# A change to a kernel

A Trainium2 kernel in raw Bass. Each change is traced through the code before it is run; then its result is given, and at the end why.

## The inputs

From the reference program:

~~~python
D_MODEL = 1024
BATCH = 1
SEQ = 512
DEPTH = 1
POOL_WIDTH = D_MODEL // 2
POOL_WINDOWS = (2, 4, 8, 16)
N_POOL_GROUPS = len(POOL_WINDOWS)
POOL_GROUP = POOL_WIDTH // N_POOL_GROUPS
N_HEADS = 8
HEAD_DIM = 64
ATTN_WIDTH = N_HEADS * HEAD_DIM
MOBA_BLOCK = 256
MOBA_TOPK = 3
Q_CHUNK = 32
D_FF = 4 * D_MODEL
N_BRANCHES = 2
IN_WIDTH = POOL_WIDTH + 3 * ATTN_WIDTH + N_BRANCHES * D_MODEL
EPS = 1e-6
NEG = -1e30
DEPTH_2 = 2
N_MIXERS = 2
N_DIFF_LAYERS = (DEPTH_2 + 1) // 2
N_SWA_LAYERS = DEPTH_2 // 2
DIFF_HEADS = 8
DIFF_HEAD_DIM = D_MODEL // DIFF_HEADS // 2
DIFF_Q_BLOCK = 128
SWA_Q_HEADS = 16
SWA_KV_HEADS = 4
SWA_GROUP = SWA_Q_HEADS // SWA_KV_HEADS
SWA_HEAD_DIM = D_MODEL // SWA_Q_HEADS
WINDOW = 128
SWA_BLOCK = WINDOW
ROPE_DIM = 64
ROPE_THETA = 10000.0
D_FF_2 = 2816
CONV_WIDTH = 3
PLE_DIM = 256
_drawn_inputs = setup_inputs
def setup_inputs(seed=0):
    out = dict(first_inputs(seed))
    for name, value in second_inputs(seed + 1).items():
        if name != "x":
            out[name + "_2"] = value
    return out
def setup_inputs(seed=0):
    import zlib
    import numpy as np
    out = dict(_drawn_inputs(seed))
    spreads = {}
    factors = {'norm_mix_pre': 3.202,
     'b_gate': 25.634,
     'pool_scale': 11.615,
     'norm_mix_post': 11.205,
     'norm_mlp_pre': 17.527,
     'norm_mlp_post': 13.638,
     'ple_norm_2': 52.101,
     'diff_lambda_2': 5.525,
     'diff_subln_2': 9.155,
     'swa_sinks_2': 29.904,
     'ffn_conv_b_2': 14.106,
     'attn_norm_2': 2.691,
     'ffn_norm_2': 5.331}
    for name, (base, spread) in spreads.items():
        noise = np.random.default_rng([zlib.crc32(name.encode()), seed]).standard_normal(out[name].shape)
        drawn = base * np.exp(spread * noise) if base else spread * noise
        out[name] = __import__('jax').numpy.asarray(drawn.astype(out[name].dtype))
    for name, factor in factors.items():
        out[name] = (out[name] * factor).astype(out[name].dtype)
    return out
~~~

## The kernel

This version passes the check below. Parts that the changes do not touch are left out, as marked.

~~~python
from contextlib import ExitStack
import numpy as np
import concourse.bass as bass
from concourse import mybir
F = mybir.dt.float32
R = mybir.dt.float32r
I32 = mybir.dt.int32
ACT = mybir.ActivationFunctionType
ALU = mybir.AluOpType
AX = mybir.AxisListType.X
S = 512
NC = 8
EPS = 1e-6
BIG = 3.0e38
NU = 6
LOOK = 4
NP = 3
# ... lines 18 to 36 left out
    def mark(self, key, by=1):
        self.n += by
        self.at[key] = self.n
        return self.sem, by
class Lane:
    def __init__(self, e):
        self.e, self.seen = e, {}
    def wait_ge(self, signal, key):
        value = 0 if isinstance(self.e, Count) else signal.at[key]
        if self.seen.get(signal.name, 0) < value:
            self.seen[signal.name] = value
            self.e.wait_ge(signal.sem, value)
class Count:
    def wait_ge(self, *a, **k):
        return self
# ... lines 52 to 54 left out
class Pool:
    def __init__(self, views):
        self.views, self.free = dict(enumerate(views)), [(i, ()) for i in range(len(views))]
    def get(self):
        assert self.free, "no buffer is free"
        i, events = self.free.pop(0)
        return i, self.views[i], tuple(events)
# ... lines 62 to 68 left out
    def take_back(self, first):
        gone = [x for x in self.free if x[0] >= first]
        self.free = [x for x in self.free if x[0] < first]
        assert len(gone) == len(self.views) - first
        for i, _ in gone:
            del self.views[i]
        return tuple(t for _, ts in gone for t in ts)
def program(nc, A, out):
    with ExitStack() as ctx:
        m = Machine(nc, ctx)
        units = Schedule(m, A, out, None).units
        table = Schedule(m, A, out, units).rows
# ... lines 81 to 92 left out
class Machine:
    def __init__(self, nc, ctx):
        def sb(name, shape, dt):
            return ctx.enter_context(nc.sbuf_tensor(name, shape, dt))
        self.ra = sb("ra", [128, 32, 2, S], R)
        self.h = sb("h", [128, NC, S], F)
        self.raw = sb("raw", [128, NP, 2, S], F)
        self.fa = sb("fa", [128, 8, S], F)
        self.tmp = sb("tmp", [128, NT, S], F)
        self.ssq = sb("ssq", [128, S], F)
        self.rb = sb("rb", [128, S], F)
        self.mask = sb("mask", [128, 642], F)
        self.rope = sb("rope", [128, 2, S], F)
        self.ident = sb("ident", [128, 128], F)
        self.ones = sb("ones", [128, 2], F)
        self.vec = sb("vec", [128, NV], F)
        self.sm = sb("sm", [128, 96], F)
        self.smi = sb("smi", [128, 4], I32)
        self.gbuf = sb("gbuf", [128, 4, S], F)
        self.cr = sb("cr", [128, S], F)[:, :]
        self.sr = sb("sr", [128, S], F)[:, :]
        self.banks = [ctx.enter_context(nc.psum_tensor(f"b{i}", [128, S], F)) for i in range(8)]
        self.parked = nc.dram_tensor("parked", (2, 128, NC, S), F, kind="Internal").ap()
# ... lines 116 to 119 left out
    def sig(self, name):
        return self.signals.setdefault(name, Signal(name))
    def hl(self, i):
        return self.ra[:, i, 0, :], self.ra[:, i, 1, :]
    def vc(self, name, i):
        return self.vec[:, V_COLS[name] + i:V_COLS[name] + i + 1]
STB = 7
# ... lines 127 to 133 left out
C2 = piece(TWO_PI - C1)
C3 = float(np.float32(TWO_PI - C1 - C2))
def sync_program(e, m, table):
    w = Lane(e)
    for n, (kind, a) in enumerate(table):
        if kind == "load":
            landed, dst, src, before = a
            for t in before:
# ... lines 142 to 151 stand in the diff
            e.dma_start(dst, src).then_inc(*parked.mark(n, 16))
        elif kind == "store":
            dst, src, scaled, stored = a
            w.wait_ge(*scaled)
            e.dma_start(dst, src).then_inc(*stored.mark(n, 16))
        elif kind == "stored":
            w.wait_ge(*a)
def gpsimd_program(e, m, table):
    w = Lane(e)
    w_high, w_low, low, els = (m.sig(k) for k in ("w_high", "w_low_p", "low_p", "elem_p"))
    for n, (kind, a) in enumerate(table):
        if kind == "constants":
            e.memset(m.ident[:, :], 0.0).then_inc(*els.mark((n, 0)))
            e.memset(m.ones[:, :], 1.0).then_inc(*els.mark((n, 1)))
# ... lines 166 to 173 stand in the diff
        elif kind == "rest" and a[4] == "p":
            dl, dh, src, rounded = a[:4]
            w.wait_ge(*rounded)
            e.tensor_tensor(dl, src, dh.bitcast(F), ALU.subtract).then_inc(*low.mark(n))
        elif kind == "sum_square" and a[3] == "p":
            q, squared, sum_ready = a[:3]
            w.wait_ge(*squared)
            w.wait_ge(*sum_ready)
            e.tensor_tensor(m.ssq[:, :], m.ssq[:, :], q, ALU.add).then_inc(*els.mark(n))
        elif kind == "rope" and a[6] == "p":
            sh, t1, sr = a[0], a[1], a[5]
            w.wait_ge(m.sig("rope_v"), (n, 0))
            w.wait_ge(*a[9])
            e.tensor_tensor(sh, sh, sr, ALU.mult).then_inc(*els.mark((n, 0)))
            w.wait_ge(m.sig("rope_v"), (n, 1))
            w.wait_ge(els, (n, 0))
            e.tensor_tensor(t1, t1, sh, ALU.add).then_inc(*els.mark(n))
        elif kind == "silu":
            z, y, conv = a
            w.wait_ge(m.sig("act"), n)
            e.tensor_tensor(y, y, z, ALU.mult).then_inc(*els.mark(n))
        elif kind == "normalize" and a[2] == "p":
            p, su, _, inverse = a
            w.wait_ge(*inverse)
            e.tensor_scalar(p, p, su, 1.0, ALU.mult, ALU.mult).then_inc(*els.mark(n))
def scalar_program(e, m, table):
    w = Lane(e)
    w_high, high, square, act, soft = (m.sig(k) for k in ("w_high", "high", "square", "act", "soft_a"))
    for n, (kind, a) in enumerate(table):
        if kind == "hold" and a[0] == "act":
            for t in a[1]:
                w.wait_ge(*t)
        elif kind == "warm":
# ... lines 207 to 213 stand in the diff
            e.activation(wh, src, ACT.Copy).then_inc(*w_high.mark(n))
        elif kind == "round":
            dst, src, made, free, scale = a
            for t in made + free:
                w.wait_ge(*t)
            if scale != 1.0:
                e.activation(src, src, ACT.Copy, scale=scale).then_inc(*high.mark((n, 0)))
                w.wait_ge(high, (n, 0))
# ... lines 222 to 238 left out
        elif kind == "copy_rb":
# ... lines 240 to 243 left out
            e.activation(m.rb[:, :], m.banks[STB][:, :], ACT.Copy).then_inc(*act.mark(n))
# ... lines 245 to 269 left out
        elif kind == "sigmoid":
            z, bias, made = a
            w.wait_ge(*made)
            if bias is None:
# ... lines 274 to 286 left out
        elif kind == "lambda":
            z, landed = a
            w.wait_ge(m.sig("stat_v"), (n, 1))
# ... lines 290 to 306 left out
def tensor_program(e, m, table):
    w = Lane(e)
    mm, score, turned, pv, stat = (m.sig(k) for k in ("mm", "score", "turned", "pv", "stat_t"))
    for n, (kind, a) in enumerate(table):
        if kind == "mm":
            (wh, wl), split_done, (xh, xl), x_ready, places, bank_free, start, stop = a
            for t in bank_free:
                w.wait_ge(*t)
            if split_done is not None:
# ... lines 316 to 318 left out
            for j, (b, c) in enumerate(places):
                ps = m.banks[b][:, :]
                e.matmul(ps, wh[:, c:c + 128], xh, start=start, stop=False)
                e.matmul(ps, wh[:, c:c + 128], xl, start=False, stop=False)
                last = e.matmul(ps, wl[:, c:c + 128], xh, start=False, stop=stop)
                if stop or j == len(places) - 1:
                    last.then_inc(*mm.mark((n, j)))
        elif kind == "hold" and a[0] == "pe":
            for t in a[1]:
                w.wait_ge(*t)
        elif kind == "score":
# ... lines 330 to 333 left out
            rr, qs, ks = slice(row, row + 64), slice(128 * i, 128 * i + 128), slice(lo, lo + nk)
# ... lines 335 to 337 left out
        elif kind == "turn":
# ... lines 339 to 341 left out
            for q in range(blocks):
                x = e.transpose(m.banks[b][:, 128 * q:128 * q + 128], src[:, 128 * q:128 * q + 128], m.ident[:, :])
            x.then_inc(*turned.mark(n))
        elif kind == "pv":
# ... lines 346 to 348 left out
            first = True
            for k, (_, kt, lo, hi) in enumerate(parts):
                vs = slice(128 * kt, 128 * kt + 128)
                ph, pl = (pt[z][:, kt, lo:hi] for z in range(2))
                dst = m.banks[b][:, 256 * pr + lo:256 * pr + hi]
                e.matmul(dst, vh[:, vs], ph, start=first, stop=False, skip_group_check=True)
                e.matmul(dst, vh[:, vs], pl, start=False, stop=False, skip_group_check=True)
                x = e.matmul(dst, vl[:, vs], ph, start=False, stop=k == len(parts) - 1, skip_group_check=True)
                first = False
            x.then_inc(*pv.mark(n))
        elif kind == "pv_halves":
# ... lines 360 to 362 left out
            for k, (_, kt, lo, hi) in enumerate(parts):
# ... lines 364 to 367 left out
            x.then_inc(*pv.mark(n))
        elif kind == "columns":
            parts, free = a[0], a[1]
            for t in free:
                w.wait_ge(*t)
            for k, (src, made) in enumerate(parts):
                w.wait_ge(*made)
                for i in range(4):
                    x = e.matmul(m.banks[STB][:, i:i + 1], src[:, 128 * i:128 * i + 128], m.ones[:, 0:1],
# ... lines 377 to 382 stand in the diff
            for t in free:
                w.wait_ge(*t)
            for q in range(4):
                x = e.matmul(m.banks[STB][:, 128 * q:128 * q + 128],
                             m.sm[:, col + q:col + q + 1].to_broadcast([128, 128]), m.ident[:, :],
                             start=True, stop=True)
            x.then_inc(*stat.mark(n))
        elif kind == "pool_mm":
# ... lines 391 to 394 left out
            e.matmul(ps, pwh[:, cs], gh, start=True, stop=False)
            e.matmul(ps, pwh[:, cs], gl, start=False, stop=False)
            e.matmul(ps, pwl[:, cs], gh, start=False, stop=True).then_inc(*mm.mark((n, 0)))
def vector_program(e, m, table):
    w = Lane(e)
    evac, low, soft, els, stat, rope = (m.sig(k) for k in ("evac", "low_v", "soft_v", "elem_v", "stat_v", "rope_v"))
    banks = m.banks
    for n, (kind, a) in enumerate(table):
# ... lines 403 to 408 stand in the diff
            e.tensor_tensor(dl, src, dh.bitcast(F), ALU.subtract).then_inc(*low.mark(n))
        elif kind == "input_low":
            (uh, ul), src, g, rounded, made, free = a
            w.wait_ge(*rounded)
            for t in made + free:
                w.wait_ge(*t)
            e.scalar_tensor_tensor(out=ul, in0=src, scalar=g, in1=uh.bitcast(F), op0=ALU.mult,
                                   op1=ALU.subtract).then_inc(*low.mark(n))
# ... lines 417 to 421 left out
        elif kind == "columns":
            D, col, sm_free, eps = a[2], a[3], a[4], a[5]
            x, y, s = banks[STB][:, 16:20], m.sm[:, col:col + 4], banks[STB][:, 32:36]
            w.wait_ge(m.sig("stat_t"), n)
            for t in sm_free:
                w.wait_ge(*t)
            if eps is None:
                e.tensor_scalar(x, banks[STB][:, 0:4], 1.0 / D, EPS, ALU.mult, ALU.add).then_inc(*stat.mark((n, 0)))
            else:
                w.wait_ge(*eps[1])
                e.scalar_tensor_tensor(out=x, in0=banks[STB][:, 0:4], scalar=1.0 / D, in1=eps[0], op0=ALU.mult,
# ... lines 433 to 439 left out
            for _ in range(3):
# ... lines 441 to 450 left out
        elif kind == "angles":
# ... lines 452 to 462 left out
            elif step == 4:
                x = e.tensor_scalar(n1, n1, MAGIC, None, ALU.subtract)
            elif step == 5:
                x = e.tensor_scalar(nh, n1, 2.0 ** -12, MAGIC, ALU.mult, ALU.add)
            elif step == 6:
                x = e.tensor_scalar(nh, nh, MAGIC, None, ALU.subtract)
# ... lines 469 to 482 left out
        elif kind == "sine":
            dst, r, reduced, which = a
            if which:
                w.wait_ge(m.sig("act"), n)
# ... lines 487 to 518 left out
        elif kind == "normalize" and a[2] == "v":
            p, su, _, inverse = a
# ... lines 521 to 536 left out
        elif kind in ("turn_low", "out_low"):
            dl, dh, src, rounded = a
            w.wait_ge(*rounded)
            e.tensor_tensor(dl, src, dh.bitcast(F), ALU.subtract).then_inc(*low.mark(n))
# ... lines 541 to 570 left out
        elif kind == "double":
# ... lines 572 to 575 left out
            e.tensor_tensor(dst[:, width:S], src[:, width:S], src[:, 0:S - width], ALU.add).then_inc(*els.mark((n, 0)))
            e.tensor_copy(dst[:, 0:width], src[:, 0:width]).then_inc(*els.mark(n))
        elif kind == "mean":
# ... lines 579 to 581 left out
            e.tensor_tensor(dst[:, 0:16], src[:, 0:16], m.vec[:, c:c + 16], ALU.mult).then_inc(*els.mark((n, 0)))
            w.wait_ge(els, (n, 0))
            e.tensor_tensor(dst[:, 0:16], dst[:, 0:16], x[:, 0:16], ALU.subtract).then_inc(*els.mark((n, 1)))
            e.scalar_tensor_tensor(out=dst[:, 16:S], in0=src[:, 16:S], scalar=1.0 / (2 << g), in1=x[:, 16:S],
                                   op0=ALU.mult, op1=ALU.subtract).then_inc(*els.mark(n))
# ... lines 587 to 602 left out
        elif kind == "residual_norm":
# ... lines 604 to 609 left out
            e.tensor_tensor(ps, y, banks[STB][:, :], ALU.mult).then_inc(*els.mark((n, 0)))
# ... lines 611 to 626 left out
        elif kind == "lambda":
            z, landed = a
            w.wait_ge(*landed)
# ... lines 630 to 635 left out
            w.wait_ge(m.sig("act"), n)
            e.tensor_tensor(m.lam, z[:, 387:388], z[:, 386:387], ALU.subtract).then_inc(*stat.mark((n, 2)))
# ... lines 638 to 640 left out
            e.tensor_scalar(m.sink8, m.vec[:, s:s + 16], 8.0, None, ALU.mult).then_inc(*stat.mark((n, 4)))
# ... lines 642 to 656 left out
        elif kind == "out_scale":
# ... lines 658 to 660 left out
            e.scalar_tensor_tensor(out=z, in0=z, scalar=m.subg, in1=banks[STB][:, :], op0=ALU.mult,
                                   op1=ALU.mult).then_inc(*els.mark(n))
        elif kind == "conv_two":
            y, z, left, right, one, times = a
            w.wait_ge(*one)
            e.scalar_tensor_tensor(out=y[:, 1:S], in0=z[:, 0:S - 1], scalar=left, in1=y[:, 1:S], op0=ALU.mult,
                                   op1=ALU.add).then_inc(*els.mark((n, 0)))
            w.wait_ge(els, (n, 0))
            e.scalar_tensor_tensor(out=y[:, 0:S - 1], in0=z[:, 1:S], scalar=right, in1=y[:, 0:S - 1], op0=ALU.mult,
                                   op1=ALU.add).then_inc(*els.mark((n, 1)))
            if times is not None:
# ... lines 672 to 682 left out
        elif kind == "final":
# ... lines 684 to 687 left out
            e.tensor_tensor(m.h[:, k, :], m.h[:, k, :], banks[STB][:, :], ALU.mult).then_inc(*els.mark(n))
def piece_time(n):
    return 0.16 + 0.53 * n / S
PSUM_READS = ("scaled_out", "scaled_q", "relu", "gated", "accumulate", "residual", "out_copy", "out_scale", "final",
              "out_low", "pool_scale")
def duration(kind, engine, a):
    if engine == "pe":
# ... lines 695 to 700 left out
        if kind in ("pv", "pv_halves"):
            return sum((3 if kind == "pv" else 2) * (0.109 if hi - lo == 128 else 0.12) for _, _, lo, hi in a[3])
        return 0.9
    if engine == "gp":
        return 0.6 if kind == "normalize" else 2.6 if kind == "rope" else 1.35
    if kind in ("row_max", "mask_min", "exp", "normalize", "turn_high", "turn_low", "combine"):
        n = a[1] if kind == "row_max" else a[0].shape[1] * (a[0].shape[2] if len(a[0].shape) == 3 else 1)
        n = S if kind in ("row_max", "combine") else n
# ... lines 709 to 711 left out
    if kind in ("reciprocal", "sum_ratio", "sink_column", "eps_sums"):
# ... lines 713 to 715 left out
    if kind in ("rope", "residual_norm", "fold_rope", "lambda"):
        return 1.5
    if kind == "conv_two":
        return 3.0 if a[5] is None else 3.7
# ... lines 720 to 722 left out
class Schedule:
    def __init__(self, m, A, out, units):
        self.m, self.plan, self.units, self.rows = m, units, [], []
        self.last = {}
        self.clock = dict(pe=0.0, ve=0.0, ac=0.0, gp=0.0)
        self.begun, self.ended = [], {}
        build(self, m, A, out)
    def row(self, kind, *args):
        self.rows.append((kind, args))
        self.begun.append(self.time_of(args))
        return len(self.rows) - 1
# ... lines 734 to 742 left out
    def done(self, engine, name, key):
        n = key[0] if isinstance(key, tuple) else key
        kind, args = self.rows[n]
        start = max(self.clock[engine], self.begun[n] + 0.06)
        took = duration(kind, engine, args)
        self.begun[n] = self.ended[(name, key)] = start + took
        self.clock[engine] = start + max(0.06, took - (0.0 if engine in ("pe", "gp") else 0.09))
        self.last[engine] = (self.m.sig(name), key)
        return self.last[engine]
    def now(self, engine):
        return (self.last[engine],) if engine in self.last else ()
class Flow:
    def __init__(self, sc):
        self.sc, self.products, self.waiting = sc, None, []
    def add(self, process):
        step = next(process, None)
        if step is not None:
# ... lines 760 to 763 left out
    def run(self, products):
        self.products = products
        sc, more = self.sc, True
        while self.waiting or more:
            ripe = []
            for entry in self.waiting:
                events = entry[2]()
                if events is not None:
                    ripe.append((sc.time_of(tuple(events)), entry))
            now = sc.clock["pe"]
# ... lines 774 to 790 left out
            self.resume(min(ripe, key=lambda x: x[0])[1])
def build(sc, m, A, out):
    h, fa, sm, banks, vec, hl, vc = m.h, m.fa, m.sm, m.banks, m.vec, m.hl, m.vc
    row, done, now, plan = sc.row, sc.done, sc.now, sc.plan
    rope, cr, sr = m.rope, m.cr, m.sr
    U_A = [hl(i) for i in range(8)]
    U_B = [hl(24 + i) for i in range(8)]
    U = list(U_A)
    WS = [hl(8 + i) for i in range(NU)]
    X0 = 8 + NU
    bank_free = [()] * 8
    st = dict(split=0, used=0)
    slot_split = [None] * NP
    unit_tok = {}
    unit_used = {}
    total = len(plan) * 2 if plan else 0
    landed_of = {}
    def put_weights(k):
# ... lines 809 to 821 stand in the diff
                put_weights(k + NP)
    def next_unit(name, idx):
        u = st["used"]
        st["used"] += 1
        if u % 2 == 0:
            sc.units.append((name, idx // 2))
        if plan is None:
            return u, WS[u % NU], None
        assert plan[u // 2] == (name, idx // 2), (plan[u // 2], name, idx)
        while st["split"] < min(total, u + 1 + min(LOOK, 1 + u)):
            put_split(st["split"])
            st["split"] += 1
        return u, WS[u % NU], unit_tok[u]
    flow = Flow(sc)
    launch = flow.add
# ... lines 837 to 840 left out
    def banks_of(lb, n):
        if None in [bank_free[b] for b in lb[:n]]:
            return None
        bs = [rot(lb) for _ in range(n)]
# ... lines 845 to 848 left out
    def multiply(unit, places, x, freed, start, stop, evac=None):
# ... lines 850 to 852 left out
        unit_used[u] = done("pe", "mm", (n, len(places) - 1))
        if stop:
            for j, (b, _) in enumerate(places):
                evac(j, b, (m.sig("mm"), (n, j)))
    def linear(name, G, K, rhs, ntiles, evac, lb, first=0):
        kk = 4 // G
        base = first * K // 4
        for g in range(ntiles // G):
            got = banks_of(lb, G)
            while got is None:
# ... lines 863 to 865 left out
            for ku in range(K // kk):
                unit = next_unit(name, base + g * (K // kk) + ku)
                for q in range(kk):
                    k = ku * kk + q
                    while rhs(k) is None:
                        yield "idle"
                    places = tuple((b, (q * G + j) * 128) for j, b in enumerate(bs))
                    multiply(unit, places, rhs(k), freed, k == 0, k == K - 1,
                             lambda j, b, t: evac(first + g * G + j, b, t))
                    freed = ()
                    yield
    def linear_pairs(name, rhs, ntiles, evac, lb):
        for j in range(ntiles):
# ... lines 879 to 881 left out
            while got is None:
# ... lines 883 to 885 left out
            for k in range(2):
                while rhs(k) is None:
                    yield "idle"
                multiply(unit, ((b, (2 * k + j % 2) * 128),), rhs(k), freed, k == 0, k == 1,
                         lambda _, b, t: evac(j, b, t))
# ... lines 891 to 894 left out
    def take_back(first):
        gone, n = [], len(T.views) - first
        while True:
            gone += [x for x in T.free if x[0] >= first]
            T.free = [x for x in T.free if x[0] < first]
# ... lines 900 to 902 left out
        for i, _ in gone:
            del T.views[i]
        return tuple(t for _, ts in gone for t in ts)
    def parts_of(dst, src, made, eng, free, tell, scale=1.0):
# ... lines 907 to 911 left out
        tell(done("ve", "low_v", n) if eng == "v" else done("gp", "low_p", n))
    stat = dict(sum_free=(), rb_use=(), cols={})
    def rstd_cols(parts, D, col, eps=None):
        n = row("columns", tuple(parts), bank_free[STB], D, col, stat["cols"].get(col, ()), eps)
        done("pe", "stat_t", n)
        bank_free[STB] = stat["cols"][col] = (done("ve", "stat_v", n),)
        return stat["cols"][col][0]
    def spread(col, rooted):
        n = row("spread", col, rooted, bank_free[STB])
        bank_free[STB] = None
        return done("pe", "stat_t", n)
    def norm(slots, sums=None, rank=-3, keep=False, two=False):
        return dict(slots=slots, tok=[None] * NC, n=0, sum=None, rb=None, spread=None, last=False, sums=sums, rank=rank, keep=keep, two=two)
    def rhs_of(x):
        return lambda k: (*x["slots"][k], x["tok"][k]) if x["tok"][k] else None
    def square(x, src, made, then=None):
        yield 0, "ac", lambda: (made,) if x["n"] == 0 or (x["sum"] and T.free) else None
        x["n"] += 1
        if x["n"] == 1:
            x["sum"] = done("ac", "square", row("square_first", src, (made,), stat["sum_free"]))
            x["left"] = NC - 1
# ... lines 933 to 935 left out
        i, q, free = T.get()
# ... lines 937 to 943 left out
        eng = "v" if x["left"] == 1 else x["sums"] or ("p" if sc.clock["gp"] + 0.5 < sc.clock["ve"] else "v")
        n = row("sum_square", q, s, x["sum"], eng)
        x["sum"] = done("ve", "elem_v", n) if eng == "v" else done("gp", "elem_p", n)
# ... lines 947 to 950 left out
    def root(x, more=None):
        made = (x["sum"], more[2]) if more else (x["sum"],)
        yield x["rank"], "pe", lambda: None if bank_free[STB] is None else (*made, *bank_free[STB])
# ... lines 954 to 957 left out
        yield -4 if x["rank"] == -2 else -3, "pe", lambda: None if bank_free[STB] is None else (v, *bank_free[STB])
# ... lines 959 to 966 left out
        bank_free[STB] = (x["rb"],)
    def scaled(x, b, tok, need=3):
        yield 0, "v", lambda: (tok, x["rb"]) if x["rb"] and len(T.free) >= need else None
        i, z, free = T.get()
        v = done("ve", "evac", row("scaled_out", z, b, x["rb"], free, tok))
        bank_free[b] = stat["rb_use"] = (v,)
        return i, z, v
    nin = [0]
    def load(dst, src, *before, after=None):
        sig = m.sig(f"in{nin[0]}")
        nin[0] += 1
# ... lines 978 to 997 stand in the diff
        yield 0, "ac", lambda: (*h_tok[k], *free)
        rounded = done("ac", "high", row("input_high", uh, h[:, k, :], g, h_tok[k], tuple(free)))
        yield 0, "v", lambda: (rounded,)
        n = row("input_low", (uh, ul), h[:, k, :], g, rounded, h_tok[k], tuple(free))
        x["tok"][k] = (done("ve", "low_v", n),)
    def input_of(x, k, gain, free):
        launch(make_u(x, k, (gain[0], gain[1] + k), free))
        launch(square(x, h[:, k, :], h_tok[k][0]))
    def input_in_bank(x, k, gain, free, b, made):
# ... lines 1007 to 1010 left out
        h_tok[k] = (done("ac", "act", row("copy_out", h[:, k, :], b, made, ())),)
        launch(square(x, h[:, k, :], h_tok[k][0]))
        yield 0, "v", lambda: h_tok[k]
        n = row("input_low", (uh, ul), ps, g, h_tok[k][0], (made,), free)
        x["tok"][k] = (done("ve", "low_v", n),)
        bank_free[b] = (x["tok"][k][0], h_tok[k][0])
    def residual_in_bank(b, j, made):
        return done("ve", "evac", row("residual", banks[b][:, :], banks[b][:, :], h[:, j, :], (made,), h_tok[j]))
    t_rope = []
    def rope_table(which, shift, add):
        yield 0, "v", lambda: () if len(T.free) > 6 else None
        (i0, ang, f0), (i1, n1, f1), (i2, nh, f2), (i3, r, f3) = (T.get() for _ in range(4))
        v = load(ang.bitcast(I32), A["pos"], *f0)
        before = (*f1, *f2, *f3)
# ... lines 1025 to 1041 left out
    def outputs(name, part, ready, scores_done, evac, early):
        def add(j, b, tok):
            h_tok[j] = bank_free[b] = (done("ve", "evac", row("residual", h[:, j, :], banks[b][:, :], h[:, j, :], (tok,),
                                                             h_tok[j])),)
# ... lines 1046 to 1059 left out
        yield from linear_pairs(name + "d", lambda k: part(6 + k) if ready(6 + k) else None, 8, evac,
                                [*LB7, STB])
    heads_used, scored = set(), set()
    def heads(n, VT, span, O, PTb, P_of, p_done, rank0, per):
# ... lines 1064 to 1078 left out
        def turns_of(t):
            for i in range(4):
                def need():
                    if (t, i) not in p_done or bank_free[tbk[0]] is None or (t and (t - 1, i // 2) not in used):
# ... lines 1083 to 1094 left out
        def products_of(t):
            for pr in range(2):
                def need():
                    if (t, 2 * pr) not in small or (t, 2 * pr + 1) not in small or VT(t) is None:
                        return None
                    if pr == 0 and bank_free[obk] is None:
# ... lines 1101 to 1125 left out
    def attention_pairs(npairs, Q, KT, VT, span, c0, sinks, mask_of, slope, O, PTb, norm_on):
# ... lines 1127 to 1130 left out
        def soft(t, i, b, score):
# ... lines 1132 to 1148 left out
            else:
                yield 0, "gp", lambda: (r,)
                p_done[(t, i)] = done("gp", "elem_p", row("normalize", p, su, norm_on, r))
        def scores(p):
            for i in range(4):
                def need():
                    if len(PB.free) < 2 or None in (bank_free[sbk[0]], bank_free[sbk[1]]):
                        return None
                    if Q(2 * p) is None or KT(2 * p) is None:
# ... lines 1158 to 1165 left out
                for t in (2 * p, 2 * p + 1):
                    k, buf, free = PB.get()
# ... lines 1168 to 1187 left out
    def attention_diff(n, Q, KT, VT, span, O, PTb):
# ... lines 1189 to 1192 left out
        def soft(t, i, bs, score):
# ... lines 1194 to 1197 left out
            for c, b in enumerate(bs):
                nm = sm[:, 24 + 4 * k + c:25 + 4 * k + c]
                v = done("ve", "soft_v", row("row_max", nm, b, score[c], ()))
                parts.append((b, (a, pb)[c], nm, su[c], v,
                              ((*x["free"], *sum1_free.get(t % 2, ())), x["pb_free"])[c]))
# ... lines 1203 to 1206 left out
            e = (m.sig("soft_a"), (r, 1))
            sum1_tok[t] = sum1_tok.get(t, ()) + (e,)
# ... lines 1209 to 1214 left out
        def scores(t):
            for i in range(4):
                def need():
                    if not PB.free or not T.free or None in (bank_free[sbk[0]], bank_free[sbk[1]]):
                        return None
                    if Q(t) is None or KT(t) is None:
# ... lines 1221 to 1224 left out
                k, a, free = PB.get()
                ti, pb, tfree = T.get()
                bs, score = [], []
                for c in range(2):
                    b = rot(sbk)
                    qh, ql, _, qt = Q(t)
                    kh, kl, _, kt_ = KT(t)
# ... lines 1232 to 1250 left out
    def v_tile(x, dst, key, gate, halves=True):
        def process(b, tok):
            i, z, v = yield from scaled(x, b, tok, 5)
            yield 0, "pe", lambda: (v, *bank_free[tbk[0]]) if gate() and bank_free[tbk[0]] is not None else None
# ... lines 1255 to 1266 left out
        return lambda _, b, tok: launch(process(b, tok))
# ... lines 1268 to 1272 left out
    def rope_tile(dst, key, scale=1.0, gate=always, free=lambda: now("pe"), eng="p", low="p"):
        def process(b, tok):
            yield 0, "v", lambda: (tok, t_cr[0]) if t_cr[0] and len(T.free) >= 5 else None
            i, sh, f1 = T.get()
            j, t1, f2 = T.get()
            n = row("rope", sh, t1, b, tok, cr, sr, eng, f1, f2, t_cr[0])
            bank_free[b] = (done("ve", "rope_v", (n, 1)),)
            g = done("ve", "rope_v", n) if eng == "v" else done("gp", "elem_p", n)
# ... lines 1281 to 1286 left out
        return lambda _, b, tok: launch(process(b, tok))
    o_tok = {}
    def parts_of_head(slot, t):
        return m.ra[:, slot, :, :].rearrange("p a b -> p (a b)")[:, 128 * (t % 2):]
    def halves_of(slot):
        x = m.ra[:, slot, :, :].rearrange("p a b -> p (a b)").rearrange("p (k z f) -> p z k f", z=2, f=64)
        return x[:, 0, :, :], x[:, 1, :, :]
    def O1(t, pv_done):
        j, r = t // 2, 64 * (t % 2)
        oh, ol = (z[r:r + 64, :] for z in hl(OO + j))
        src, other = banks[obk][r:r + 64, :], banks[obk][64 - r:128 - r, :]
# ... lines 1298 to 1308 left out
        o_tok[j] = o_tok.get(j, ()) + (lo,)
# ... lines 1310 to 1318 left out
    def small_consts():
        yield 0, "v", lambda: () if len(T.free) > 4 else None
        i, z, free = T.get()
        n = row("lambda", z, load(z[:, 0:256], A["lam"], *free))
# ... lines 1323 to 1325 left out
    def layer_input(l, k, free):
        yield 0, "ac", lambda: () if len(T.free) > 4 else None
        i, z, f = T.get()
        t_p = load(z, A["p"][l][:, k, :], *f)
# ... lines 1330 to 1333 left out
    def park(l):
        def f(j, b, tok):
            def process():
                yield 0, "ac", lambda: (tok,) if len(T.free) > 2 else None
                i, z, free = T.get()
                c = done("ac", "act", row("copy_out", z, b, tok, free))
                bank_free[b] = (c,)
                sig = m.sig(f"parked{l}{j}")
                n = row("park", m.parked[l][:, j, :], z, c, sig)
                sc.begun[n] += 3.0
                parked[(l, j)] = (sig, n)
                T.release(i, (sig, n))
            launch(process())
        return f
    def layer_projection(l, lb):
        rp = lambda k: (*hl(24 + k), pts[(l, k)]) if (l, k) in pts else None
        yield from linear_pairs(f"p_p{l}", rp, 8, park(l), lb)
    OO = X0 + 6
    def first_block():
# ... lines 1353 to 1364 stand in the diff
            def process(b, tok):
                gate = lambda: j < 2 or j - 2 in scored
                if gain is None:
                    i, z, v = yield from scaled(u, b, tok, 5)
                else:
                    yield 0, "v", lambda: (tok, u["rb"]) if u["rb"] and len(T.free) >= 5 else None
                    i, z, free = T.get()
                    v = done("ve", "evac", row("scaled_q", z, b, gain, u["rb"], free, tok))
                    bank_free[b] = stat["rb_use"] = (v,)
# ... lines 1374 to 1378 left out
            return lambda _, b, tok: launch(process(b, tok))
        def pool_in(g):
            def process(b, tok):
                i0, x, v = yield from scaled(u, b, tok, 5)
                yield 0, "v", lambda: (v,) if len(T.free) > 3 else None
                (i1, y1, f1), (i2, y2, f2) = T.get(), T.get()
# ... lines 1385 to 1396 left out
            return lambda _, b, tok: launch(process(b, tok))
# ... lines 1398 to 1412 left out
        for j in range(1, 4):
            gate = lambda j=j: j < 2 or 2 * j - 3 in heads_used
            for name, ev in (("w_q", qk_tile(j, 0, qs(j))), ("w_k", qk_tile(j, 1, None)),
                             ("w_v", v_tile(u, VV + j % 2, ("v", j), gate))):
                yield from linear(name, 1, 8, rhs_u, 1, ev, lb, first=j - 1)
# ... lines 1418 to 1422 left out
        def pool_weights():
            yield 0, "ac", lambda: () if len(T.free) > 2 and 7 in heads_used else None
            i, raw, free = T.get()
            t = load(raw, A["pool_w"], *free)
# ... lines 1427 to 1429 left out
            yield from parts_of(pw_parts, raw, (t,), "v", lambda: now("pe"), tell)
        pool_done = {}
        def pool_product(g):
            yield 0, "pe", lambda: (*pw_tok, *p_in[g], *bank_free[LB7[0]]) if (
                pw_tok and g in p_in and T.free and bank_free[LB7[0]] is not None) else None
            b = rot(LB7)
            n = row("pool_mm", pw_parts, slice(128 * g, 128 * g + 128), hl(PY + g), b, (*bank_free[b], *pw_tok, *p_in[g]))
            t = done("pe", "mm", (n, 0))
            bank_free[b] = None
            i, z, free = T.get()
# ... lines 1440 to 1480 left out
        rhs_o1 = lambda k: (*hl(OO + k), o_tok[k]) if len(o_tok.get(k, ())) == 2 else None
# ... lines 1482 to 1484 left out
        yield from linear("w_gp", 2, 8, rhs_u, 2, evac_g(0), LB2, first=0)
        yield from linear("w_ga", 2, 8, rhs_u, 2, evac_g(8), LB2, first=0)
# ... lines 1487 to 1489 left out
        for jj in range(4):
            if jj:
                yield from linear("w_gp", 2, 8, rhs_u, 2, evac_g(0), LB7, first=2 * jj)
                yield from linear("w_ga", 2, 8, rhs_u, 2, evac_g(8), LB7, first=2 * jj)
            if jj == 3:
                t_u_free = now("pe")
            yield from linear("w_bp", 2, 4, rhs_p, 2, evac_bp, LB7, first=2 * jj)
            yield from linear("w_ba", 2, 4, rhs_o1, 2, evac_ba, LB7, first=2 * jj)
        rhs_m = lambda k: (*hl(MM[k]), m_tok[k]) if k in m_tok else None
        def post_norm(gain, nxt, u_free, spare):
            yn = norm(None, rank=-2, keep=True, two=True)
            u = norm(U_A, rank=-2 if nxt[0] == "attn" else -3)
            def residual(k):
                yield 0, "v", lambda: (yn["rb"], y_tok[k], *bank_free[spare[0]]) if yn["rb"] and (
                    bank_free[spare[0]] is not None) and (k < 2 or u["tok"][k - 2]) else None
# ... lines 1505 to 1509 left out
                if k + 1 < NC:
                    launch(residual(k + 1))
                else:
                    bank_free[STB] = (v,)
# ... lines 1514 to 1531 left out
        def evac_up(blk):
            def f(j, b, tok):
                q = j - 4 * blk
                def process():
                    if blk == 0:
                        yield 0, "ac", lambda: (tok,) if len(T.free) > 1 else None
                        i, z, free = T.get()
# ... lines 1539 to 1543 left out
                    else:
                        yield 0, "v", lambda: (tok, u2["rb"]) if u2["rb"] and len(T.free) > 1 else None
                        i, z, free = T.get()
# ... lines 1547 to 1556 left out
        def evac_acc(first, last, yn):
            def f(j, b, tok):
                if first:
                    y_tok[j] = done("ac", "act", row("copy_out", y_chunk(j), b, tok, h_tok[j]))
# ... lines 1561 to 1569 left out
        for blk in range(NB + 1):
# ... lines 1571 to 1576 left out
            if blk < NB:
                yield from linear("w_up", 4, 8, rhs_u2, 4, evac_up(blk), LB7, first=4 * blk)
            if blk == NB:
                yn3, u3 = post_norm("mlp_post", ("attn", 0), now("pe"), [4, 5, 6])
            if blk >= 1:
                yield from linear("w_down", 1, 4, rhs_a(blk - 1), 8, lambda j, bk, t, b=blk: evac_acc(b == 1, b == NB, yn3)(
                    j - 8 * (b - 1), bk, t), LB7, first=8 * (blk - 1))
# ... lines 1584 to 1586 left out
    def residual_to(nxt, u, free):
        def f(j, b, tok):
            v = done("ve", "evac", row("residual", h[:, j, :], banks[b][:, :], h[:, j, :], (tok,), h_tok[j]))
            h_tok[j] = bank_free[b] = (v,)
# ... lines 1591 to 1596 left out
    def second_block_diff(u):
# ... lines 1598 to 1602 left out
        def O2(t, pv_done):
            yield 0, "ac", lambda: (pv_done,) if T.free else None
            i, z, f1 = T.get()
# ... lines 1606 to 1608 left out
            j, q, f2 = T.get()
# ... lines 1610 to 1613 left out
            yield -5, "pe", lambda: None if bank_free[STB] is None else (sq, *bank_free[STB])
            v = rstd_cols(((q, sq),), 128.0, 12, (sm[:, 64:68], eps))
            T.release(j, *now("pe"))
            yield -5, "pe", lambda: None if bank_free[STB] is None else (v, *bank_free[STB])
# ... lines 1618 to 1620 left out
            bank_free[STB] = (w,)
# ... lines 1622 to 1625 left out
        attention_diff(8,
# ... lines 1627 to 1629 left out
                       lambda i: (0, S), O2, PT2)
# ... lines 1631 to 1635 left out
        for t in range(1, 8):
# ... lines 1637 to 1639 left out
            for name, ev in (("d_q", rope_tile(base, ("q2", t), 0.125, gate)), ("d_k", rope_tile(base + 1, ("k2", t), 1.0, gate)),
                             ("d_v", v_tile(u, VV + t % 2, ("v2", t), vgate, False)))[1 if t == 1 else 0:]:
                yield from linear(name, 1, 8, rhs_u, 1, ev, lb, first=t - (2 if name == "d_q" else 1))
# ... lines 1643 to 1648 left out
    def ffn2(l, u, slots, nxt_gain):
# ... lines 1650 to 1652 left out
        T.lend([cr, sr], *now("ve"), *now("gp"))
        pl = {}
        def fetch():
            yield 0, "ac", lambda: heads_end
            for j in range(0, NC, 2):
                pl[j] = pl[j + 1] = load(fa[:, j:j + 2, :], m.parked[l][:, j:j + 2, :], *heads_end, parked[(l, j)],
# ... lines 1659 to 1699 left out
        def up(b):
            G, off = (4, 4 * b) if b < 5 else (2, 20)
            sfx, fst = ("", 4 * b) if b < 5 else ("t", 0)
            for val in (False, True):
                ev = evac_conv(b, val)
                yield from linear(f"f_{'gv'[val]}{l}{sfx}", G, 8, rhs_u, G, lambda j, bk, t: ev(j - fst + off, bk, t),
                                  LB7, first=fst)
# ... lines 1707 to 1829 left out
    def whole():
# ... lines 1831 to 1834 left out
        x, _ = yield from ffn2(1, u, None, None)
# ... lines 1836 to 1937 left out
~~~

## The check

Each version is built for the chip and then run in the instruction-level simulator with its race detector on. The run must end, and the outputs must be finite and agree with the reference within bounds. A version can fail by a data race, a semaphore race, a deadlock, NaN or inf, wrong values, a read of memory that it has not written, or a refusal by the build. The simulator fills memory that was never written with NaN and refuses most reads of bytes that still belong to an earlier tile. The race detector takes semaphore waits and drains, with what follows from them, as order. Queue order serves between TensorE's matmuls and transposes, except in the row-tile case below; on another engine it does not order a compute instruction's write after an earlier compute instruction's read, whatever the distance. It also counts as data races, when nothing orders them, two engines on one PSUM bank and 32-partition quadrant, reads included; two matmuls from different row tiles of one tiling mode into one bank and quadrant; and two Pool instructions in which different Q7 cores both read or both write the same 16 partitions, the cores being counted from each operand's start partition. A wait on an engine's compute instruction covers its earlier compute instructions. Most reads of SBUF or PSUM bytes last written under another tensor's name are refused, padding included.

## Change 1, to the kernel above

~~~diff
--- before.py
+++ after.py
@@ -142,10 +142,10 @@
                 w.wait_ge(*t)
             e.dma_start(dst, src).then_inc(*landed.mark(n, 16))
         elif kind == "weights":
-            slot, src, split_of_slot, landed = a
+            slot, units, src, split_of_slot, landed = a
             if split_of_slot is not None:
                 w.wait_ge(*split_of_slot)
-            e.dma_start(m.raw[:, slot, :, :].rearrange("p a b -> p (a b)"), src).then_inc(*landed.mark(n, 16))
+            e.dma_start(m.raw[:, slot, units, :].rearrange("p a b -> p (a b)"), src).then_inc(*landed.mark(n, 16))
         elif kind == "park":
             dst, src, copied, parked = a
             w.wait_ge(*copied)
@@ -166,8 +166,8 @@
             w.wait_ge(els, (n, 0))
             e.affine_select(out=m.ident[:, :], in_=m.ident[:, :], compare_op=ALU.not_equal, fill=1.0, base=0,
                             pattern=[[-1, 128]], channel_multiplier=1).then_inc(*els.mark(n))
-        elif kind == "split":
-            src, (wh, wl), landed, unit_used = a
+        elif kind == "split" and a[4] == "p":
+            src, (wh, wl), landed, unit_used, _ = a
             w.wait_ge(*landed)
             w.wait_ge(w_high, n)
             e.tensor_tensor(wl, src, wh.bitcast(F), ALU.subtract).then_inc(*w_low.mark(n))
@@ -207,7 +207,7 @@
             w.wait_ge(*a[0])
             e.activation(m.sm[:, 94:95], m.ones[:, 0:1], ACT.Copy).then_inc(*act.mark(n))
         elif kind == "split":
-            src, (wh, wl), landed, unit_used = a
+            src, (wh, wl), landed, unit_used, _ = a
             w.wait_ge(*landed)
             if unit_used is not None:
                 w.wait_ge(*unit_used)
@@ -377,6 +377,11 @@
                                  start=k == 0 and i == 0, stop=k == len(parts) - 1 and i == 3,
                                  skip_group_check=True)
             x.then_inc(*stat.mark(n))
+        elif kind == "busy":
+            b, count = a
+            for q in range(count):
+                x = e.matmul(m.banks[b][:, 0:128], m.ident[:, :], m.ident[:, :], start=True, stop=True)
+            x.then_inc(*stat.mark(n))
         elif kind == "spread":
             col, rooted, free = a
             w.wait_ge(*rooted)
@@ -403,6 +408,11 @@
         if kind == "hold" and a[0] == "dve":
             for t in a[1]:
                 w.wait_ge(*t)
+        elif kind == "split" and a[4] == "v":
+            src, (wh, wl), landed, unit_used, _ = a
+            w.wait_ge(*landed)
+            w.wait_ge(m.sig("w_high"), n)
+            e.tensor_tensor(wl, src, wh.bitcast(F), ALU.subtract).then_inc(*m.sig("w_low_v").mark(n))
         elif kind == "rest" and a[4] == "v":
             dl, dh, src, rounded = a[:4]
             w.wait_ge(*rounded)
@@ -809,13 +819,17 @@
         slot = k % NP
         name, i = plan[k]
         sig = m.sig(f"raw{slot}")
-        landed_of[k] = (sig, row("weights", slot, A[name][i], slot_split[slot], sig))
+        landed_of[2 * k] = landed_of[2 * k + 1] = (sig, row("weights", slot, slice(0, 2), A[name][i], slot_split[slot], sig))
+    def put_first_weights(z):
+        name, i = plan[0]
+        sig = m.sig(f"first{z}")
+        landed_of[z] = (sig, row("weights", 0, slice(z, z + 1), A[name][i][:, S * z:S * z + S], None, sig))
     def put_split(u):
         k = u // 2
         slot = k % NP
-        n = row("split", m.raw[:, slot, u % 2, :], WS[u % NU], landed_of[k], unit_used.get(u - NU))
+        n = row("split", m.raw[:, slot, u % 2, :], WS[u % NU], landed_of[u], unit_used.get(u - NU), "p" if u else "v")
         done("ac", "w_high", n)
-        unit_tok[u] = done("gp", "w_low_p", n)
+        unit_tok[u] = done("gp", "w_low_p", n) if u else done("ve", "w_low_v", n)
         if u % 2:
             slot_split[slot] = unit_tok[u]
             if k + NP < len(plan):
@@ -978,20 +992,27 @@
         n = row("load", sig, dst, src, before)
         sc.begun[n] = max(sc.begun[n], sc.clock["pe"]) + 3.5 if after is None else after
         return (sig, n)
+    if plan:
+        put_first_weights(0)
     h_tok = [(load(h[:, 0, :], A["x"][:, 0, :], after=0.0),)]
-    t_vec = load(vec[:, :], A["vec"], after=0.0)
+    t_gain = load(vec[:, 0:NC], A["vec"][:, 0:NC], after=0.0)
     for i, (a, b) in enumerate(((1, 2), (2, 4), (4, 6), (6, 8))):
-        if plan and i < NP:
+        if plan and i == 0:
+            put_first_weights(1)
+        elif plan and i < NP:
             put_weights(i)
-        h_tok += [(load(h[:, a:b, :], A["x"][:, a:b, :], after=(1.0, 3.0, 6.0, 7.5)[i]),)] * (b - a)
+        h_tok += [(load(h[:, a:b, :], A["x"][:, a:b, :], after=(0.5, 3.0, 5.0, 6.5)[i]),)] * (b - a)
+    t_vec = load(vec[:, NC:], A["vec"][:, NC:], after=7.5)
     t_cst = load(m.mask[:, 0:S], A["alibi"])
     n = row("constants")
     row("warm", (m.sig("elem_p"), (n, 1)))
     t_id = done("gp", "elem_p", n)
     row("hold", "pe", (t_id,))
+    done("pe", "stat_t", row("busy", STB, 17))
+    sc.clock["pe"] = 0.0
     row("hold", "dve", (t_id,))
-    row("hold", "act", (t_vec,))
-    row("hold", "dve", (t_vec,))
+    row("hold", "act", (t_gain,))
+    row("hold", "dve", (t_gain,))
     def make_u(x, k, gain, free):
         uh, ul = x["slots"][k]
         g = vc(*gain)
@@ -1353,12 +1374,20 @@
         nonlocal OO
         QK, VV, OO, PY, PT1 = X0, X0 + 4, X0 + 6, X0 + 10, X0 + 14
         u = norm(U_A, "v", -2)
+        if plan:
+            put_split(0)
+            st["split"] = 1
         launch(make_u(u, 0, ("mix_pre", 0), ()))
         while u["tok"][0] is None:
             yield "idle"
         launch(square(u, h[:, 0, :], h_tok[0][0]))
         for k in range(1, NC):
             input_of(u, k, ("mix_pre", 0), ())
+        def vectors():
+            yield 0, "v", lambda: (t_vec,) if u["n"] == NC else None
+            row("hold", "dve", (t_vec,))
+            row("hold", "act", (t_vec,))
+        launch(vectors())
         rhs_u = rhs_of(u)
         p_in = {}
         def qk_tile(j, which, gain):
~~~

### Trace

1. The diff, hunk by hunk.
 - Sync "weights": takes an extra `units` slice, and the DMA writes `m.raw[:, slot, units, :]`.
 - GpSimd "split": runs only for rows whose `a[4] == "p"`.
 - ScalarE "split": unpacks a fifth field.
 - TensorE "busy": `count` matmuls of `m.ident` into bank b, columns 0:128, counted on `stat_t`.
 - VectorE "split" with "v": writes `wl`, reads `src` in `m.raw`, increments `w_low_v`.
 - `put_weights`: `landed_of` is keyed by unit. `put_first_weights(z)` loads half z of slot 0 on signal `first{z}`. `put_split` sends unit 0 to VectorE.
 - Input loads: `vec` is split into columns 0:8 (`t_gain`) and the rest (`t_vec`), and the holds wait on `t_gain`. A "busy" row of 17 goes to STB (bank 7).
 - `first_block`: `put_split(0)` early, and a `vectors` process that places the holds on `t_vec`.

2. Shapes of the halves. `put_first_weights(0)` copies `A[name][i][:, 0:512]` into `m.raw[:, 0, 0:1, :]`, rearranged to [128, 512]; z=1 copies 512:1024 into half 1. The old copy put both halves down as [128, 1024]. The same bytes are filled.

3. Landing waits. Unit 0 waits on `first0` and unit 1 on `first1`, each at 16, one DMA per signal. Units 2k and 2k+1 share `raw{slot}`. For k=0 `raw0` is not incremented, so its first increment comes from k=3 and `mark` gives 16 there. Nothing else increments `first0` and `first1`, and each later load on a `raw{slot}` is issued only after a split that waited for the earlier one, so no wait can be met by a different DMA.

4. "busy": are the operands legal and ordered? `m.ident` is fp32 in SBUF, the output is 128 fp32 columns inside one 2 KiB bank, and `start=True` on each. `row("hold", "pe", (t_id,))` precedes it, so the identity is finished. Bank 7 keeps `bank_free[STB] == ()`; the first later user printed is "columns", whose matmuls are TensorE's own and start with `start=k == 0 and i == 0`. VectorE reads bank 7 only after `w.wait_ge(m.sig("stat_t"), n)`, which covers earlier TensorE work. The bank holds identity values in other columns, but "columns" reads 0:4, which it rewrites. This access is ordered.

5. Unit 0 on VectorE, operands. `wl` is the low part of `WS[0]`, `wh` is waited for by `w.wait_ge(m.sig("w_high"), n)`, and `src` by `w.wait_ge(*landed)`. `unit_tok[0]` becomes `(w_low_v, n)`, so the consumer receives the VectorE event as `split_done`. The lines under `if split_done is not None` are left out. The write of `wl` itself has no earlier reader to wait for, since `unit_used.get(-6)` is None.

6. Reuse of `WS[0]` at unit 6. ScalarE waits `unit_used[0]`, an mm event, before rewriting `wh`; GpSimd waits for that `w_high` before rewriting `wl`. The printed chain covers TensorE's reads of unit 0.

7. Reuse of raw slot 0. Who reads it first, and what does the next DMA wait for? Readers of half 0: ScalarE (unit 0's `wh`) and VectorE (unit 0's `wl`). Readers of half 1: ScalarE and GpSimd (unit 1). `put_split(1)` has k=0, slot 0, and sets `slot_split[slot] = unit_tok[u]`, that is `(w_low_p, n1)`, GpSimd's unit 1 event. It then calls `put_weights(3)`, since 0 + NP = 3. That row has slot 0, `slice(0, 2)`, and `split_of_slot = (w_low_p, n1)`. Sync waits for that one event and writes both halves, including `m.raw[:, 0, 0, :]`.

8. Does that event cover VectorE's read of half 0? Before the change both low parts were GpSimd's, so a wait on unit 1 covered unit 0. Now unit 0's subtract is on VectorE. GpSimd's unit 1 waits `first1` and `w_high` of unit 1. ScalarE's `w_high` increments follow its own order: unit 0's `wh`, then unit 1's. VectorE's subtract waits on ScalarE's unit 0, but nothing in this chain waits on VectorE's `w_low_v`.

9. Could ScalarE have waited for VectorE, indirectly, before unit 1? The rows of `first_block` are: `put_split(0)`; then the steps of `make_u` for k=0, "input_high" on ScalarE (waiting on h and an empty `free`) and "input_low" on VectorE. ScalarE does not wait on that. Once `u["tok"][0]` is set, `launch` only advances each process to its first yield, as `next(process, None)` shows. Then `linear` reaches `next_unit`: u=0, limit `min(total, 0 + 1 + min(4, 1))` = 2, `st["split"]` is 1, so `put_split(1)` is emitted at once. Squares for k ≥ 1 would take a T buffer whose first free list is `()`, so they bring no VectorE wait either. Lines between 1398 and 1412 and parts of `whole` are left out; the printed rows supply no such wait.

10. Could GpSimd or sync be ordered by something else? GpSimd's earlier printed work is "constants"; the sums go to VectorE because `norm(U_A, "v", -2)` sets `sums` to "v". Sync's earlier rows are the first weights, x, gain, vec and alibi loads, all with empty `before`, and weights for k=1 and 2, with `slot_split` None. Sync's only relevant wait is `w_low_p` at unit 1. VectorE's read of half 0 and the DMA's write of half 0 are therefore unordered, a write after read.

11. Does real timing hide it? VectorE's subtract very likely finishes well before GpSimd's unit 1, so the values may come out right. The detector counts order through waits and drains, with what follows from them, so timing does not help. The Trainium skill's overview states that engines run in parallel and synchronize only through semaphores.

12. The `vec` split. The first reads use `vc("mix_pre", k)`. If "mix_pre" starts at column 0, columns 0:8 suffice; the `V_COLS` layout is not printed. `scaled_q` needs `u["rb"]`, which follows the sum of all eight squares; "vectors" becomes ready when `u["n"] == NC`. "lambda" reads `m.vec` on VectorE, and where `small_consts` is launched is left out, so a second unordered read is possible but not shown.

13. Progress. `vectors` needs only the squares to be issued, and the holds wait on a DMA without any `before`. `first1` is issued on sync with no wait. No cycle arises in the printed rows.

14. Weighing. The certain fault is in steps 7 to 10: the DMA for weights k=3 overwrites half 0 of raw slot 0 after waiting on GpSimd's unit 1 only, while VectorE's unit 0 subtract reads that half and nothing orders the two. It arises early in the run on every schedule the printed rows allow. The `vec` question in step 12 would be the same class. The forecast is a data race on `m.raw`.

Verdict before the run: it fails with a data race (chance of passing: 8 in 100).

### Result

The version failed with a data race.

~~~text
RaceCondition: Single-core race (core 0)
WRITE(raw) without proper synchronization with prior op READ(raw) which is DVE instruction #1, but this WRITE is only synchronized with DVE instructions through #0. The current op is SDMA packets on HWDGE queue of SP (qSPDynamicHW) engines 0,1,2,3,4,5,6,7,8,9,10,11,12,13,14,15 (#12 on engine 0).
Prior Instruction I-17197 : DVE TensorTensor wait:S[w_high]>=1 out=[dt.float32r@ra_set+8704:[[32768, 128], [1, 512]]] in=[dt.float32@raw_set:[[3072, 128], [1, 512]], dt.float32@ra_set+8192:[[32768, 128], [1, 512]]] op=AluOpType.subtract  update:S[w_low_v]++1
Current Instruction I-65 :  SP DMACopy wait:S[w_low_p]>=1 out=[dt.float32@raw_set:[[3072, 128], [1, 1024]]] in=[dt.float32@in_w_first_set+393216:[[1024, 128], [1, 1024]]] queue=qSPDynamicHW mode=Copy oob_is_err=True cce_op=AluOpType.bypass single_packet=False ant_dge_precooked=True  update:S[raw0]+=16
~~~

## Trying a fix

Steps 7 to 10 found this fault. I-17197 is VectorE's unit 0 subtract, which reads the first 512 columns of raw slot 0; I-65, counted on `raw0`, overwrites all 1024 after `w_low_p` >= 1 alone. The refill must also wait for `w_low_v` >= 1.

~~~diff
--- before.py
+++ after.py
@@ -144,6 +144,6 @@
         elif kind == "weights":
             slot, units, src, split_of_slot, landed = a
-            if split_of_slot is not None:
-                w.wait_ge(*split_of_slot)
+            for t in split_of_slot or ():
+                w.wait_ge(*t)
             e.dma_start(m.raw[:, slot, units, :].rearrange("p a b -> p (a b)"), src).then_inc(*landed.mark(n, 16))
         elif kind == "park":
@@ -832,5 +832,5 @@
         unit_tok[u] = done("gp", "w_low_p", n) if u else done("ve", "w_low_v", n)
         if u % 2:
-            slot_split[slot] = unit_tok[u]
+            slot_split[slot] = (unit_tok[u], unit_tok[u - 1])
             if k + NP < len(plan):
                 put_weights(k + NP)
~~~

Each refill now waits for both units' subtracts, so `raw0` follows VectorE's read. For later pairs both events are on `w_low_p` and the second wait is dropped by `Lane.seen`. VectorE's subtract needs only `first0` and ScalarE's `w_high`, so no cycle arises. `time_of` likely accepts the nested tuple, as other rows carry such tuples. The remaining risk is a hidden race on `m.vec` in "lambda", whose launch is not printed. Chance of passing: 84 in 100.

The patched version passed the check.

The run confirms that the patched version orders the slot 0 refill after both subtracts; it was not run on a chip. The patch cures the fault and gives up only a refill ahead of VectorE's subtract. "must also wait" is too strong: GpSimd's unit 1 split could wait for `w_low_v` instead. "needs only" omits the VectorE holds on `t_id` and `t_gain`. That `time_of` takes the tuple was guessed from left-out lines; no `m.vec` race showed.

## Why change 1 failed

By the check's stated rule, a wait on an engine's compute instruction covers that engine's earlier compute instructions, and another engine's only where waits or drains lead back to them; none here leads to VectorE's subtract. Before the change both subtracts ran on GpSimd, so the odd unit's token alone covered the pair. On a chip nothing holds the DMA back for VectorE's subtract either: the Trainium skill's overview says engines synchronize only through semaphores and calls unsynced access a real hazard. The subtract would usually finish first; not run.

The trace in hindsight. The forecast was right. Steps 7 and 8 decided it. The recounts hold: `next_unit` at u=0 gives a limit of 2, and 0 + NP is 3. Steps 9 and 10 lean on left-out lines for the absence of any indirect VectorE wait; the message, with order only through #0, settles that there was none reaching #1. Step 12's doubt about reading `vec` too early and step 13's progress question are settled in simulation: the patched version keeps the split `vec` loads and the `vectors` process, and passes.

To carry over. When one of several readers of a shared buffer moves to another engine, check every token that guards the buffer's reuse: a wait that covered the earlier reader by its engine's order no longer does, so the refill must be ordered after each engine's last reader.
